# A change to a kernel

A Trainium2 kernel in raw Bass. Each change is traced through the code before it is run; then its result is given, and at the end why.

## The inputs

From the reference program:

~~~python
D_MODEL = 1024
BATCH = 1
SEQ = 1024
DEPTH = 2
DEC_BATCH = 8
DEC_SEQ = 1
PAST_LEN = 2048
PAGE_SIZE = 128
N_EVEN = (DEPTH + 1) // 2
N_ODD = DEPTH // 2
H_A = 4
DK_A = D_MODEL // 8
DV_A = D_MODEL // 8
CONV_A = 4
CHUNK_A = 64
H_B = 8
DH_B = D_MODEL // 16
Q_BLOCK = 128
FORGET_BIAS = 9.0
D_CONV = D_MODEL
CONV_C = 31
N_MEM = 256
H_X = 4
DH_X = D_MODEL // H_X
D_FF = 4 * D_MODEL
EPS = 1e-6
W_QK_A = H_A * DK_A
W_V_A = H_A * DV_A
W_B = H_B * DH_B
W_CONV_A = 2 * W_QK_A + W_V_A
OFF_ZA = W_CONV_A
OFF_AA = OFF_ZA + W_V_A
OFF_BA = OFF_AA + H_A
OFF_QB = OFF_BA + H_A
OFF_KB = OFF_QB + W_B
OFF_VB = OFF_KB + W_B
OFF_FB = OFF_VB + W_B
P_EVEN = OFF_FB + H_B
kernel_name = 'hybrid_gdn_fox_conformer_step'
F32 = jnp.float32
~~~

The reference program's inputs, by name, type and shape:

~~~text
x_prompt: float32 [1, 1024, 1024]
x_sample: float32 [8, 1, 1024]
mem_prompt: float32 [1, 256, 1024]
cache_fox_k: float32 [1, 160, 128, 8, 64]
cache_fox_v: float32 [1, 160, 128, 8, 64]
cache_fox_logf: float32 [1, 160, 128, 8]
page_table: int32 [8, 16]
state_gdn: float32 [1, 8, 4, 128, 128]
state_gdn_conv: float32 [1, 8, 3, 1536]
state_cfm_conv: float32 [1, 8, 30, 1024]
cache_mem_k: float32 [2, 8, 256, 4, 256]
cache_mem_v: float32 [2, 8, 256, 4, 256]
norm_mix: float32 [2, 1024]
w_in_e: float32 [1, 1024, 3600]
conv_a: float32 [1, 4, 1536]
a_log: float32 [1, 4]
dt_bias: float32 [1, 4]
gnorm_a: float32 [1, 128]
b_f: float32 [1, 8]
w_out_e: float32 [1, 1024, 1024]
w_pw1: float32 [1, 1024, 2048]
b_pw1: float32 [1, 2048]
w_dw: float32 [1, 31, 1024]
b_dw: float32 [1, 1024]
ln_g: float32 [1, 1024]
ln_b: float32 [1, 1024]
w_pw2: float32 [1, 1024, 1024]
norm_mem: float32 [2, 1024]
norm_x: float32 [2, 1024]
w_xq: float32 [2, 1024, 1024]
w_xkv: float32 [2, 1024, 2048]
w_xo: float32 [2, 1024, 1024]
norm_f: float32 [2, 1024]
w_up: float32 [2, 1024, 4096]
w_down: float32 [2, 4096, 1024]
norm_out: float32 [1024]
~~~

## The kernel

This version passes the check below. Parts that the changes do not touch are left out, as marked.

~~~python
from contextlib import ExitStack, contextmanager
import concourse.bass as bass
from concourse import mybir
P = 128
D = 1024
KC = D // P
SEQ, NB = 1024, 8
T = SEQ + NB
N3 = T // 3
QT = SEQ // P
PAST, PAGE = 2048, 128
NPG = PAST // PAGE
HA, HB, DHB = 4, 8, 64
HX, DHX, NMEM = 4, 256, 256
# ... lines 15 to 22 left out
AX = mybir.AxisListType
ds = bass.ds
# ... lines 25 to 46 left out
class Steps:
    def __init__(self, eng, sem):
        self.eng, self.sem, self.n, self.at = eng, sem, 0, None
    def link(self, ins):
        self.n += 1
        ins.then_inc(self.sem, 1)
        self.eng.wait_ge(self.sem, self.n if self.at is None else self.at + self.n)
    @contextmanager
    def loop(self, trips, per):
        entry = self.n
        with self.eng.Fori(0, trips) as i:
            self.at, self.n = i * per + entry, 0
            yield i
            assert self.n == per, f"{self.n} linked steps in a round, not {per}"
        self.at, self.n = None, entry + trips * per
def build(nc, xT_in, memT_in, vecs_in, wall, wgate_in, st_gconv_in, st_cconv_in, pages_in, kpool, vpool, fpool, st_gdn,
          cmk, cmv, yT, fkT, fv, flf, gdn_p, gconv, gkeep, gdn_s, cconv, ckeep, mkT, mv):
    ctx = ExitStack()
    with ctx:
        def sb(name, shape, dt=F32):
# ... lines 67 to 69 left out
        xT = sb("xT", [P, KC, T])
        hT = sb("hT", [P, KC, T])
# ... lines 72 to 74 left out
        wk = sb("wk", [P, 8850])
        vec = sb("vec", [P, NVEC])
        ident = sb("ident", [P, P])
# ... lines 78 to 88 left out
        lf = sb("lf", [P, 9, 8])
# ... lines 90 to 92 left out
        pages = wk[0:1, 8550:8550 + NB * NPG].bitcast(I32)
        pagec = sb("pagec", [P, 1], I32)
        ps = ctx.enter_context(nc.psum_tensor("ps", [P, 8, 512], F32))
        def v(name, c=0, n=1):
            return vec[:, VOFF[name][0] + c:VOFF[name][0] + c + n]
        def part(buf, off, *shape):
            n = 1
            for s in shape:
                n *= s
            flat = buf[:, off:off + n]
            if len(shape) == 1:
                return flat
            names = "abcd"[:len(shape)]
            return flat.rearrange(f"p ({' '.join(names)}) -> p {' '.join(names)}",
                                  **{a: s for a, s in zip(names[1:], shape[1:])})
        bigf = big[:, :, :].rearrange("p a b -> p (a b)")
        hTf = hT[:, :, :].rearrange("p a b -> p (a b)")
        aTf = aT[:, :, :].rearrange("p a b -> p (a b)")
        psf = ps[:, :, :].rearrange("p a b -> p (a b)")
# ... lines 112 to 120 left out
        stored = sem("stored")
# ... lines 122 to 125 left out
        S = {}
        def pool_consts(pool):
# ... lines 128 to 140 left out
            for s in range(7):
                b = 1 << s
                half = lev[:, s, :].rearrange("p (k t r) -> p k t r", t=2, r=b)[:, :, 0, :]
# ... lines 144 to 197 left out
        def act_norm(act, n, src, width, wait):
            wait(act)
            for c in range(KC):
                if c >= 2:
                    act.wait_ge(nm_add, 8 * n + c - 1)
                nc.scalar.activation(sq[:, c % 2, 0:width], src[:, c, :], ACT.Square).then_inc(nm_sq, 1)
# ... lines 204 to 213 left out
        def dve_norm(dve, n, src, dst, width, gain, wait_dst=None):
# ... lines 215 to 230 left out
        def pe_product(pe, name, pairs, src, width, wait_src):
            wait_src(pe)
            p0, g0 = PAIR0[name], GROUP0[name]
            cols = [(n * N3, N3) for n in range(3)] if width == T else [(0, width)]
            with pe.Fori(0, pairs) as i:
                for s in range(2):
                    pe.wait_ge(w_loaded[s], i * 16 + 16 * (p0 + 1))
                    for o in range(2):
                        j = 2 * s + o
                        st = (g0 + j) % 2
                        pe.wait_ge(psum_free, i * 4 + (g0 + j - 1))
                        for k in range(KC):
                            for n, (c0, cn) in enumerate(cols):
                                ins = nc.tensor.matmul(ps[:, 3 * st + n, 0:cn], w[:, s, k, o * P:(o + 1) * P],
                                                       src[:, k, c0:c0 + cn], start=(k == 0), stop=(k == KC - 1))
                        ins.then_inc(psum_ready, 1)
        def epilogue(eng, name, pairs, op):
            g0 = GROUP0[name]
            with eng.Fori(0, pairs) as i:
                for j in range(4):
                    eng.wait_ge(psum_ready, i * 4 + (g0 + j + 1))
# ... lines 252 to 254 left out
        def after(*pairs):
            def wait(eng):
                for s, n in pairs:
                    eng.wait_ge(s, n)
            return wait
        def freed(name, pairs):
            return (psum_free, GROUP0[name] + 4 * pairs)
        def store(pool, dst, src):
            n_stored[0] += 1
            pool.dma_start(dst, src).then_inc(stored, 16)
# ... lines 265 to 312 left out
        def act_gates(act):
# ... lines 314 to 319 left out
            for src, dst in ((G_GC, G_E), (G_KD, G_KD), (G_EL, G_EL)):
                nc.scalar.activation(gt[:, :, dst, :], gt[:, :, src, :], ACT.Exp).then_inc(gates_exp, 1)
        def dve_gates(dve):
# ... lines 323 to 326 left out
            bias = v("gate_bias", 0, 16).rearrange("p (a n) -> p a n", a=1).to_broadcast([P, 9, 16])
# ... lines 328 to 370 left out
        NT = 2 * QT
        def blk(n):
            return n // QT, n % QT, (n % QT + 1) * P
        def pe_fox(pe):
            with pe.Fori(0, 4) as i:
# ... lines 376 to 387 left out
                def scores(n):
                    h, t, wd = blk(n)
                    if n >= 2:
                        pe.wait_ge(fox_m, i * NT + (n - 1))
                    for c0 in range(0, wd, 512):
                        cn = min(512, wd - c0)
                        ins = nc.tensor.matmul(psf[:, (n % 2) * 1024 + c0:(n % 2) * 1024 + c0 + cn],
                                               f_q[64 * h:64 * h + 64, t * P:t * P + P],
                                               f_k[64 * h:64 * h + 64, c0:c0 + cn], start=True, stop=True)
                    ins.then_inc(fox_s, 1)
                def turn(n):
                    h, t, wd = blk(n)
                    pe.wait_ge(fox_e, i * NT + (n + 1))
                    if n:
                        pe.wait_ge(fox_ptc, i * NT + n)
# ... lines 403 to 405 left out
                def values(n):
                    h, t, wd = blk(n)
                    pe.wait_ge(fox_ptc, i * NT + (n + 1))
                    if n >= 2:
                        pe.wait_ge(fox_on, i * NT + (n - 1))
                    for kt in range(t + 1):
                        ins = nc.tensor.matmul(ps[:, 6 + n % 2, 0:64], f_pt[:, n % 2, kt * P:kt * P + P],
# ... lines 413 to 423 stand in the diff
                ins.then_inc(fox_ot, 1)
        def act_fox(act):
            act.sem_inc(fox_otc, 1)
            with act.Fori(0, 4) as i:
# ... lines 428 to 438 stand in the diff
                    nc.scalar.activation(f_pt[:, n % 2, 0:wd], psf[:, 2048:2048 + wd], ACT.Copy).then_inc(fox_ptc, 1)
                act.wait_ge(fox_ot, i + 1)
                nc.scalar.activation(aT[:, ds(i + 4, 1), 0:SEQ].rearrange("p a n -> p (a n)"), psf[:, 0:SEQ], ACT.Copy)\
                    .then_inc(fox_otc, 1)
        def pool_fox(pool):
            pool.wait_ge(*freed("q_fox", 1))
# ... lines 445 to 450 left out
        def dve_fox(dve):
            PER = NT * 3
            with S["dve"].loop(4, PER) as i:
                link, vv = S["dve"].link, nc.vector
                def soft(n):
                    h, t, wd = blk(n)
                    dve.wait_ge(fox_s, i * NT + (n + 1))
                    dve.wait_ge(fox_cbc, i * 2 + 2)
                    if n >= 2:
                        dve.wait_ge(fox_pt, i * NT + (n - 1))
                    link(vv.tensor_tensor(f_s[:, n % 2, 0:wd], psf[:, (n % 2) * 1024:(n % 2) * 1024 + wd],
                                          f_neg[:, h, 0:wd], ALU.add))
                    link(vv.tensor_tensor(f_s[:, n % 2, t * P:wd], f_s[:, n % 2, t * P:wd], neg_qk[:], ALU.add))
                    vv.tensor_reduce(f_st[:, 1, n:n + 1], f_s[:, n % 2, 0:wd], AX.X, ALU.max, negate=True)\
                        .then_inc(fox_m, 1)
                def out(n):
                    h, t, wd = blk(n)
                    dve.wait_ge(fox_o, i * NT + (n + 1))
                    link(vv.reciprocal(f_st[:, 3, n:n + 1], f_st[:, 2, n:n + 1]))
                    if n == 0:
                        dve.wait_ge(fox_otc, i + 1)
# ... lines 472 to 498 stand in the diff
            pool.wait_ge(fox_otc, 5)
            for n, src in ((0, qf), (1, kf)):
                dst = (s_q, s_k)[n]
                nc.gpsimd.tensor_copy(dst, src[:, :, SEQ:T]).then_inc(fs["small"], 1)
            pool.wait_ge(in_loaded, 80)
# ... lines 504 to 525 stand in the diff
                                          s_lft.rearrange("p (t h) -> p h t", h=HB)[:, h, :], ident[:])
            ins.then_inc(fs["lft"], 1)
            pe.wait_ge(fs["lftot"], 1)
            pe.wait_ge(fs["lfc"], 1)
            for h in range(HB):
                to = psf[:, 2048 + h * P:2048 + (h + 1) * P]
                nc.tensor.matmul(to, later[:], s_lf[:, h, :], start=True, stop=False)
                nc.tensor.matmul(to, s_tot[:, h:h + 1].to_broadcast([P, P]), page_later[:], start=False, stop=True)
            for h in range(HB):
# ... lines 535 to 551 stand in the diff
            nc.tensor.matmul(ps[:, 3, 0:64], s_mc[0:64, :].to_broadcast([64, P]), ident[0:64, 0:64], start=True, stop=True)\
                .then_inc(fs["mb"], 1)
# ... lines 554 to 626 stand in the diff
            link(vv.tensor_tensor(s_mb, ps[:, 3, 0:64].rearrange("p (b h) -> p b h", h=HB), s_sn, ALU.max))
            mb = s_mb.rearrange("p b (a h) -> p b a h", a=1).to_broadcast([P, NB, NPG, HB])
            link(vv.tensor_tensor(s_sn, s_sn, s_mb, ALU.subtract))
            vv.tensor_tensor(s_sc, s_sc, mb, ALU.subtract).then_inc(fs["sh"], 1)
            dve.wait_ge(fs["ex"], 1)
            vv.tensor_reduce(s_sum, s_sc.rearrange("p b g h -> p b h g"), AX.X, ALU.add).then_inc(fs["sum"], 1)
            dve.wait_ge(fs["ex"], 2)
            dve.wait_ge(fs["tot"], 1)
            link(vv.tensor_tensor(s_rs, ps[:, 2, 128:192].rearrange("p (b h) -> p b h", h=HB), s_sn, ALU.add))
# ... lines 636 to 657 stand in the diff
            g0 = GROUP0["conv"]
            act.wait_ge(conv_pad, 1)
            with act.Fori(0, 3) as i:
                for j in range(4):
                    st = (g0 + j) % 2
                    act.wait_ge(psum_ready, i * 4 + (g0 + j + 1))
                    nc.scalar.activation(c_tail[:, ds(i * 4 + j, 1), :].rearrange("p a n -> p (a n)"),
                                         ps[:, 3 * st + 2, N3 - NB - 3:N3], ACT.Copy)
                    nc.scalar.activation(thirds(c_raw[:, 3:T + 3]), psum_set(st), ACT.Copy).then_inc(psum_free, 1)
                    act.wait_ge(conv_done, i * 4 + (j + 1))
                    chunk = big[:, ds(i * 4 + j, 1), :].rearrange("p a n -> p (a n)")
                    nc.scalar.activation(chunk, chunk, ACT.Silu).then_inc(conv_silu, 1)
        def dve_conv(dve):
# ... lines 671 to 677 stand in the diff
                    chunk = big[:, ds(i * 4 + j, 1), :].rearrange("p a n -> p (a n)")
                    for t in range(CA):
                        tap = vec[:, ds(i * 16 + (w0 + 4 * j + t), 1)]
                        row = c_st[:, ds(i * 4 + j, 1), t, :].rearrange("p a n -> p (a n)") if t < 3 else c_raw[:, SEQ + 3:]
                        if t == 0:
                            link(vv.tensor_scalar(chunk[:, SEQ:T], row, tap, None, ALU.mult))
                            link(vv.tensor_scalar(chunk[:, 0:SEQ], c_raw[:, 0:SEQ], tap, None, ALU.mult))
                            continue
                        link(vv.scalar_tensor_tensor(out=chunk[:, SEQ:T], in0=row, scalar=tap, in1=chunk[:, SEQ:T],
                                                     op0=ALU.mult, op1=ALU.add))
                        ins = vv.scalar_tensor_tensor(out=chunk[:, 0:SEQ], in0=c_raw[:, t:t + SEQ], scalar=tap,
                                                      in1=chunk[:, 0:SEQ], op0=ALU.mult, op1=ALU.add)
# ... lines 690 to 695 stand in the diff
        def act_squares(act, src, heads, scale):
            n0 = l2_n[0]
            for h in range(heads):
                if h >= 2:
                    act.wait_ge(l2_ps, n0 + h - 1)
                nc.scalar.activation(sq[:, h % 2, :], src[:, h, :], ACT.Square).then_inc(l2_sq, 1)
# ... lines 702 to 720 left out
        gd = {n: sem("gd_" + n) for n in ("st", "bc", "n", "p", "dt", "ex", "kt", "vt", "kb", "lt", "l", "lc", "ed",
# ... lines 722 to 733 left out
        def per_token(kind):
            return cst[:, :, kind, :].rearrange("p a (h n) -> p a h n", n=1).to_broadcast([P, 2, HA, P])
        def split(ap):
            return ap.rearrange("p (a h) n -> p a h n", a=2)
        def over8(m):
            return m.rearrange("p (a n) -> p a n", a=1).to_broadcast([P, 2 * HA, P])
# ... lines 740 to 746 stand in the diff
                    .then_inc(gd["st"], 1)
                pool.wait_ge(gd["kt"], i + 1)
# ... lines 749 to 751 left out
                for s in range(1, 7):
                    if s == 1:
                        pool.wait_ge(gd["ed"], i * 7 + 1)
# ... lines 755 to 760 stand in the diff
                for x in xs:
                    ins = op(x)
                ins.then_inc(gd[done], 1)
            with pe.Fori(0, QT // 2) as i:
# ... lines 765 to 774 left out
                each(lambda x: nc.tensor.transpose(P67[:, x, :], vS[:, x, :], ident[:]), "vt")
                pe.wait_ge(gd["lt"], i + 1)
                each(lambda x: nc.tensor.transpose(P01[:, x, :], LT[:, x, :], ident[:]), "l")
                for s in range(1, 7):
# ... lines 779 to 789 stand in the diff
                    mm(P01[:, x, :], E_[:, x, :], vb[:, x, :], start=True, stop=True)
                each(lambda x: mm(P23[:, x, :], kbg[:, x, :], E_[:, x, :], start=True, stop=True), "u")
                pe.wait_ge(gd["uc"], i * 2 + 2)
                for a in range(2):
                    hs = range(4 * a, 4 * a + 4)
                    pe.wait_ge(gd["s"], i * 2 + (a + 1))
# ... lines 796 to 801 stand in the diff
                        ins = mm(P45[:, 4 + x % 4, :], vn[:, x, :], AT[:, x, :], start=False, stop=True)
                    ins.then_inc(gd["o"], 1)
        def act_gdn(act):
            act.sem_inc(gd["oc"], 1)
            with act.Fori(0, QT // 2) as i:
                act.wait_ge(gd["p"], i * 4 + 2)
                nc.scalar.activation(ktok, P67, ACT.Copy).then_inc(gd["kt"], 1)
                act.wait_ge(gd["dt"], i + 1)
                nc.scalar.activation(DT, DT, ACT.Exp).then_inc(gd["ex"], 1)
                act.wait_ge(gd["l"], i + 1)
                nc.scalar.activation(L_, P01, ACT.Copy).then_inc(gd["lc"], 1)
# ... lines 813 to 818 stand in the diff
                for a in range(2):
                    act.wait_ge(gd["o"], i * 2 + (a + 1))
                    nc.scalar.activation(big[:, 8:12, ds(i * 256 + a * P, P)], P45[:, 4:8, :], ACT.Copy)\
                        .then_inc(gd["oc"], 1)
        def dve_gdn(dve):
# ... lines 824 to 827 left out
            with S["dve"].loop(QT // 2, 16) as i:
# ... lines 829 to 843 left out
                dve.wait_ge(gd["ex"], i + 1)
# ... lines 845 to 854 left out
                vv.tensor_tensor(D_, over8(ident[:, :]), D_, ALU.subtract).then_inc(gd["ed"], 1)
# ... lines 856 to 874 left out
        NS = HA * NB
# ... lines 876 to 908 left out
        def dve_gdn_rows(dve):
# ... lines 910 to 920 left out
            pr = ps[:, 6, 0:2 * NS].rearrange("p (h b t) -> p h b t", b=NB, t=2)
# ... lines 922 to 924 left out
            vv.tensor_tensor(cols[:, 8:12], g_qk, pr[:, :, :, 1], ALU.add).then_inc(gs["vn"], 1)
# ... lines 926 to 969 left out
        xa = {n: sem("xa_" + n) for n in ("mem", "kd", "vd", "q", "qs", "s", "m", "e", "p", "t", "tc", "o", "oc", "col",
# ... lines 971 to 993 left out
        def pool_cross(pool, l, norm_mem):
            pool.dma_start(m_raw, memT_in).then_inc(xa["mem"], 16)
            pool.wait_ge(*freed(f"mk{l}", 2))
            store(pool, mkT[l].rearrange("(c p) m -> p c m", p=P), m_k)
            pool.wait_ge(*freed(f"mv{l}", 2))
            store(pool, mv[l].rearrange("(t p) n -> p t n", p=P), m_v)
            pool.wait_ge(*freed(f"xq{l}", 2))
# ... lines 1001 to 1004 left out
            def ring_loop(src, done, used):
                with pool.Fori(0, NB // 2) as r:
                    for s in range(2):
                        pool.wait_ge(xa["free"], r * 2 + (16 * l + used + s + 1))
                        pool.dma_start(x_ring[:, s], src[l, ds(r * 2 + s, 1)].rearrange("a (t p) n -> p (a t) n", p=P))\
                            .then_inc(xa[f"{done}{s}"], 16)
            ring_loop(cmk, "ring", 0)
            ring_loop(cmv, "vr", NB)
        def pe_cross(pe, l):
            mm = nc.tensor.matmul
            def scores(r, e):
                pe.wait_ge(xa["qs"], r * 2 + (8 * l + e + 1))
                pe.wait_ge(xa["e"], r * 2 + (8 * l + e + 1))
                for h in range(HX):
                    for c in range(2):
                        ins = mm(psf[:, e * 1024 + h * 256:e * 1024 + h * 256 + 256], x_q[:, e, 2 * h + c, :],
                                 m_k[:, 2 * h + c, :], start=(c == 0), stop=(c == 1))
                ins.then_inc(xa["s"], 1)
# ... lines 1023 to 1037 left out
            pe.wait_ge(*freed(f"xq{l}", 2))
# ... lines 1039 to 1050 left out
            nc.tensor.transpose(ps[0:32, 2, 0:P], r_mx.rearrange("p b h -> p (b h)"), ident[:]).then_inc(xa["mt"], 1)
# ... lines 1052 to 1056 left out
            pe.wait_ge(xa["pr"], l + 1)
            with pe.Fori(0, NB // 2) as r:
                for s in range(2):
                    pe.wait_ge(xa[f"vr{s}"], r * 16 + 16 * (4 * l + 1))
                    pe.wait_ge(xa["pvc"], r * 2 + (8 * l + s + 1))
# ... lines 1062 to 1066 left out
                    ins.then_inc(xa["pv"], 1)
            pe.wait_ge(xa["pvc"], 8 * l + 2 + NB)
        def act_cross(act, l):
            if l == 0:
                for k, n in (("e", 2), ("tc", 1), ("oc", 2), ("pvc", 2)):
                    act.sem_inc(xa[k], n)
            with act.Fori(0, 4) as r:
# ... lines 1074 to 1079 left out
                for e in range(2):
# ... lines 1081 to 1084 left out
                    nc.scalar.activation(hT[:, :, ds(r * 256 + e * P, P)], psf[:, 3072:4096].rearrange("p (c n) -> p c n", n=P),
                                         ACT.Copy).then_inc(xa["oc"], 1)
            with act.Fori(0, NB) as b:
                act.wait_ge(xa["qbc"], b + (8 * l + 1))
                nc.scalar.activation(r_col, aT[:, :, ds(b + SEQ, 1)].rearrange("p c a -> p (c a)"), ACT.Copy)\
                    .then_inc(xa["col"], 1)
                act.wait_ge(xa["qb"], b + (8 * l + 1))
                nc.scalar.activation(r_qb, psf[:, 0:D], ACT.Copy).then_inc(xa["q"], 1)
            act.wait_ge(xa["sh"], l + 1)
            nc.scalar.activation(r_sc, r_sc, ACT.Exp).then_inc(xa["ex"], 1)
            with act.Fori(0, NB // 2) as r:
                for s in range(2):
                    act.wait_ge(xa["pv"], r * 2 + (8 * l + s + 1))
                    nc.scalar.activation(hT[:, :, ds(r * 2 + (SEQ + s), 1)].rearrange("p c a -> p (c a)"),
                                         ps[:, 4 + s, 0:KC], ACT.Copy).then_inc(xa["pvc"], 1)
        def dve_cross(dve, l):
            vv = nc.vector
            with S["dve"].loop(4, 2) as r:
                link = S["dve"].link
                for e in range(2):
                    dve.wait_ge(xa["s"], r * 2 + (8 * l + e + 1))
                    vv.tensor_reduce(x_st[:, e, 0, :], psf[:, e * 1024:e * 1024 + 1024].rearrange("p (h n) -> p h n", h=HX),
                                     AX.X, ALU.max, negate=True).then_inc(xa["m"], 1)
                for e in range(2):
                    dve.wait_ge(xa["e"], r * 2 + (8 * l + e + 3))
                    link(vv.reciprocal(x_st[:, e, 2, :], x_st[:, e, 1, :]))
                    rs = x_st[:, e, 2, :].rearrange("p (h n) -> p h n", n=1).to_broadcast([P, HX, NMEM])
                    vv.tensor_tensor(x_p[:, e], x_p[:, e], rs, ALU.mult).then_inc(xa["p"], 1)
            link = S["dve"].link
            dve.wait_ge(xa["oc"], 8 * l + 10)
            if l == 0:
                dve.sem_inc(xa["qbc"], 1)
                dve.sem_inc(xa["free"], 2)
            with S["dve"].loop(NB // 2, 2) as r:
                link = S["dve"].link
                for s in range(2):
                    dve.wait_ge(xa["q"], r * 2 + (8 * l + s + 1))
                    dve.wait_ge(xa[f"ring{s}"], r * 16 + 16 * (4 * l + 1))
                    dve.wait_ge(xa["qbc"], r * 2 + (8 * l + s + 1))
                    link(vv.tensor_tensor(r_prod, x_ring[:, s], r_qb.rearrange("p (a n) -> p a n", a=1).to_broadcast([P, 2, D]),
                                          ALU.mult))
                    dve.sem_inc(xa["free"], 1)
                    vv.tensor_reduce(r_sc[:, ds(r * 2 + s, 1), :, :].rearrange("p a m h -> p (a m h)"),
                                     r_prod.rearrange("p m (h n) -> p (m h) n", n=DHX), AX.X, ALU.add).then_inc(xa["qbc"], 1)
            link = S["dve"].link
            dve.wait_ge(xa["qbc"], 8 * l + 9)
            vv.tensor_reduce(r_mx, r_sc.rearrange("p b m h -> p b h m"), AX.X, ALU.max).then_inc(xa["mx"], 1)
            dve.wait_ge(xa["mt"], l + 1)
            vv.tensor_reduce(r_mc[0:32, :], ps[0:32, 2, 0:P], AX.X, ALU.max).then_inc(xa["mc"], 1)
            dve.wait_ge(xa["mb"], l + 1)
# ... lines 1135 to 1137 left out
            vv.tensor_tensor(r_sc, r_sc, over_mem(r_mb), ALU.subtract).then_inc(xa["sh"], 1)
            dve.wait_ge(xa["ex"], l + 1)
            vv.tensor_reduce(r_sum, r_sc.rearrange("p b m h -> p b h m"), AX.X, ALU.add).then_inc(xa["sum"], 1)
            dve.wait_ge(xa["tot"], l + 1)
            link(vv.reciprocal(r_rs, ps[:, 2, 128:160].rearrange("p (b h) -> p b h", h=HX)))
            vv.tensor_tensor(r_sc, r_sc, over_mem(r_rs), ALU.mult).then_inc(xa["pr"], 1)
            with dve.Fori(0, NB) as b:
                dve.wait_ge(xa["pv"], b + (8 * l + 1))
                dve.sem_inc(xa["free"], 1)
# ... lines 1147 to 1168 left out
        cm = {n: sem("cm_" + n) for n in ("pad", "st", "glu", "sg", "out", "sum", "ps", "mean", "bc", "cp", "xc", "silu")}
# ... lines 1170 to 1175 left out
        def pool_conformer(pool):
            pool.wait_ge(*freed("xo0", 2))
# ... lines 1178 to 1180 left out
        def act_pw1(act):
# ... lines 1182 to 1186 left out
            with act.Fori(0, 4) as i:
                for j in range(4):
# ... lines 1189 to 1193 left out
                    else:
                        act.wait_ge(cm["glu"], i * 2 + (j - 1))
                        nc.scalar.activation(thirds(d_sg[:, j - 2, :]), psum_set((g0 + j) % 2), ACT.Sigmoid,
                                             bias=vec[:, ds(i * 2 + (b0 + 8 + j - 2), 1)]).then_inc(psum_free, 1)
        def dve_conformer(dve):
            vv, g0 = nc.vector, GROUP0["pw1"]
            w0, bd = VOFF["w_dw"][0], VOFF["b_dw"][0]
            dve.sem_inc(cm["glu"], 2)
            dve.wait_ge(cm["st"], 16)
            with S["dve"].loop(4, 2 * 34) as i:
                link = S["dve"].link
                for j in range(2):
# ... lines 1206 to 1213 left out
                    bias = vec[:, ds(c + bd, 1)]
# ... lines 1215 to 1234 left out
            ins.then_inc(cm["sum"], 1)
# ... lines 1236 to 1238 left out
        def pe_mean(pe):
            pe.wait_ge(cm["sum"], 1)
# ... lines 1241 to 1249 left out
        def act_mean(act):
            act.wait_ge(cm["ps"], 1)
            nc.scalar.activation(sm[:, 0:9], ps[:, 6, 0:9], ACT.Copy, scale=1.0 / D).then_inc(cm["mean"], 1)
            act.wait_ge(cm["bc"], 1)
            nc.scalar.activation(rbc, psf[:, 0:T], ACT.Copy).then_inc(cm["cp"], 1)
        def act_swish(act):
            for c in range(KC):
                act.wait_ge(nm_out, 40 + c + 1)
                nc.scalar.activation(hT[:, c, :], hT[:, c, :], ACT.Silu, bias=v("ln_b", c)).then_inc(cm["silu"], 1)
# ... lines 1259 to 1272 left out
        def _(pool):
            S["pool"] = Steps(pool, pool_steps)
            pool_consts(pool)
            pool_fox(pool)
            store(pool, fkT.rearrange("(c p) t -> p c t", p=P), kf)
            store(pool, fv[0:SEQ, :].rearrange("(t p) n -> p t n", p=P), vf)
            store(pool, fv[SEQ:T, :], vs)
# ... lines 1280 to 1291 stand in the diff
            pool.wait_ge(gn["u"], 4)
            pool_cross(pool, 0, 1)
            pool_conformer(pool)
            pool.wait_ge(cm["out"], 8)
            store(pool, cconv, glu[:, :, GW - (CC - 1) - NB:GW])
            pool.wait_ge(stored, 16 * n_stored[0])
# ... lines 1298 to 1300 left out
            pool.wait_ge(stored, 16 * n_stored[0])
        @block.scalar
        def _(act):
            S["act"] = Steps(act, act_steps)
            act.wait_ge(consts_ready, 1)
            act_norm(act, 0, xT, T, after((in_loaded, 80)))
            act_values(act)
            epilogue(act, "k_fox", 1, copy_to(kf))
            epilogue(act, "q_fox", 1, copy_to(qf, float(DHB) ** -0.5))
            act_gates(act)
            act_fox(act)
# ... lines 1312 to 1317 stand in the diff
            act.wait_ge(gs["vn"], 1)
            act_squares(act, big[:, 8:12, :], HA, 1.0 / P)
            def cross(l):
                act_norm(act, M_NORM[l], m_raw, NMEM, after((xa["mem"], 16 * (l + 1))))
                act_memory(act, l)
                act_norm(act, X_NORM[l], xT, T, after())
# ... lines 1324 to 1340 left out
        def _(dve):
            S["dve"] = Steps(dve, dve_steps)
            dve.wait_ge(consts_ready, 1)
            dve_norm(dve, 0, xT, hT, T, "norm_mix0")
            dve_gates(dve)
# ... lines 1346 to 1356 stand in the diff
                dve_cross(dve, l)
                residual(dve, f"xo{l}", 2)
            def mlp(l):
                dve_norm(dve, F_NORM[l], xT, hT, T, f"norm_f{l}")
# ... lines 1361 to 1372 left out
        def _(pe):
            pe.wait_ge(consts_ready, 1)
            pe_norm(pe, 0, T)
            pe_values(pe)
            pe_product(pe, "k_fox", 1, hT, T, after())
            pe_product(pe, "q_fox", 1, hT, T, after())
# ... lines 1379 to 1386 stand in the diff
            pe_head_norm(pe)
            pe_product(pe, "out", 2, aT, T, after((gn["u"], HA), (fs["out"], 2)))
            def cross(l):
                pe_norm(pe, M_NORM[l], NMEM)
                pe_product(pe, f"mk{l}", 2, m_n, NMEM, after((nm_out, 8 * (M_NORM[l] + 1))))
                pe_mem_values(pe, l)
                pe.wait_ge(*freed(f"mv{l}", 2))
# ... lines 1394 to 1479 left out
~~~

## The check

Each version is built for the chip and then run in the instruction-level simulator with its race detector on. The run must end, and the outputs must be finite and agree with the reference within bounds. A version can fail by a data race, a semaphore race, a deadlock, NaN or inf, wrong values, a read of memory that it has not written, or a refusal by the build. The simulator fills memory that was never written with NaN and refuses most reads of bytes that still belong to an earlier tile.

## Change 1, to the kernel above

~~~diff
--- before.py
+++ after.py
@@ -413,11 +413,14 @@
                                                vf[:, kt, ds(i * P + h * 64, 64)], start=(kt == 0), stop=(kt == t))
                     ins.then_inc(fox_o, 1)
                 scores(0)
+                scores(1)
                 for n in range(NT):
-                    if n + 1 < NT:
-                        scores(n + 1)
                     turn(n)
-                    values(n)
+                    if n + 2 < NT:
+                        scores(n + 2)
+                    if n:
+                        values(n - 1)
+                values(NT - 1)
                 pe.wait_ge(fox_on, i * NT + NT)
                 for t in range(QT):
                     ins = nc.tensor.transpose(psf[:, t * P:t * P + P], f_o[:, t, :], ident[:])
@@ -428,11 +431,16 @@
                 for h in range(2):
                     act.wait_ge(fox_cb, i * 2 + (h + 1))
                     nc.scalar.activation(f_neg[:, h, :], psf[:, 0:SEQ], ACT.Copy, scale=-1.0).then_inc(fox_cbc, 1)
-                for n in range(NT):
+                def exps(n):
                     h, t, wd = blk(n)
                     act.wait_ge(fox_m, i * NT + (n + 1))
                     nc.scalar.activation(f_s[:, n % 2, 0:wd], f_s[:, n % 2, 0:wd], ACT.Exp, bias=f_st[:, 1, n:n + 1],
                                          accum_out=f_st[:, 2, n:n + 1]).then_inc(fox_e, 1)
+                exps(0)
+                for n in range(NT):
+                    if n + 1 < NT:
+                        exps(n + 1)
+                    h, t, wd = blk(n)
                     act.wait_ge(fox_pt, i * NT + (n + 1))
                     if n >= 2:
                         act.wait_ge(fox_o, i * NT + (n - 1))
@@ -472,27 +480,32 @@
                     vv.tensor_scalar(f_o[:, t, h * 64:h * 64 + 64], ps[:, 6 + n % 2, 0:64],
                                      f_st[:, 3, n:n + 1], None, ALU.mult).then_inc(fox_on, 1)
                 soft(0)
+                soft(1)
                 for n in range(NT):
-                    if n + 1 < NT:
-                        soft(n + 1)
-                    out(n)
-        fs_names = ("small", "turned", "lf", "lft", "lftot", "lfc", "bias", "col", "qb", "qc", "ring0", "ring1", "free", "sc",
-                    "snp", "sn", "mx", "mt", "mc", "mb", "sh", "ex", "sum", "tot", "pr", "vring0", "vring1", "pv", "pvc", "out")
+                    if n + 2 < NT:
+                        soft(n + 2)
+                    if n:
+                        out(n - 1)
+                out(NT - 1)
+        fs_names = ("small", "turned", "lf", "lft", "lftot", "lfc", "bias", "biasc", "qb", "qbc", "ring0", "ring1", "free",
+                    "snp", "snc", "back", "sn", "mx", "mt", "mc", "mb", "sh", "ex", "sum", "tot", "pr", "vring0", "vring1", "pvc", "out")
         fs = {n: sem("fs_" + n) for n in fs_names}
-        s_ring = part(aTf, 0, 2, 4, 512)
-        s_q, s_k, s_v = (part(wk, 7000 + 32 * n, 4, NB) for n in range(3))
-        s_qb = part(wk, 0, 512)
+        xTf = xT[:, :, :].rearrange("p a b -> p (a b)")
+        s_ring = part(xTf, 0, 2, 4, 512)
+        s_qb = part(xTf, 4096, NB, 512)
+        s_pr = part(xTf, 4096, NB, NPG, HB)
+        s_o = part(xTf, 5120, NB, 8)
+        s_pv = part(xTf, 5184, 4, NB)
+        s_sn = part(xTf, 8192, NB, HB)
+        s_q, s_k, s_v = (part(wk, o, 4, NB) for o in (6240, 6272, 7768))
         s_prod = part(wk, 512, 2048)
         s_sc = part(wk, 2560, NB, NPG, HB)
         s_lft = part(wk, 3584, 1024)
         s_lf = part(wk, 4608, HB, P)
         s_tot = part(wk, 5632, HB)
-        s_col = part(wk, 5640, 4)
         s_qk = part(wk, 5648, 32)
-        s_sn, s_mx, s_mb, s_sum, s_rs, s_cq = (part(wk, 5700 + 64 * n, NB, HB) for n in range(6))
+        s_mx, s_mb, s_sum, s_rs, s_cq = (part(wk, 5764 + 64 * n, NB, HB) for n in range(5))
         s_mc = part(wk, 6100, 1)
-        s_o = part(wk, 6104, NB, 8)
-        s_pv = part(wk, 6200, 4, NB)
         def heads_even_odd(ap, odd):
             return ap.rearrange("p b (c t) -> p t c b", t=2)[:, odd]
         def pool_fox_rows(pool):
@@ -504,22 +517,36 @@
             pool.indirect_dma_start(out=s_lft, out_offset=None, in_=fpool.rearrange("g t h -> g (t h)"),
                                     in_offset=bass.IndirectOffsetOnAxis(ap=pagec[:, 0:1].bitcast(mybir.dt.uint32), axis=0))\
                 .then_inc(fs["lf"], 16)
-            def page_loop(src, done, used):
-                with pool.Fori(0, 16) as r:
-                    for s in range(2):
-                        pool.wait_ge(fs["free"], r * 2 + (s + 1 + used))
-                        for g in range(4):
-                            pg = pool.value_load(pages[0:1, ds(r * 8 + (4 * s + g), 1)], min_val=0,
-                                                 max_val=src.shape[0] - 1)
-                            pool.dma_start(s_ring[:, s, g, :], src[ds(pg, 1)].rearrange("a p n -> p (a n)"))\
-                                .then_inc(fs[f"{done}{s}"], 16)
-            page_loop(kpool, "ring", 0)
-            page_loop(vpool, "vring", 32)
+        def load_pages(eng, src, r, s, done):
+            for g in range(4):
+                pg = eng.value_load(pages[0:1, ds(r * 8 + (4 * s + g), 1)], min_val=0, max_val=src.shape[0] - 1)
+                eng.dma_start(s_ring[:, s, g, :], src[ds(pg, 1)].rearrange("a p n -> p (a n)"))\
+                    .then_inc(fs[f"{done}{s}"], 16)
+        def pool_key_pages(pool):
+            with pool.Fori(0, 16) as r:
+                for s in range(2):
+                    pool.wait_ge(fs["free"], r * 2 + (s + 1))
+                    load_pages(pool, kpool, r, s, "ring")
+        def pool_value_pages(pool, i, u):
+            for s in range(2):
+                pool.wait_ge(fs["free"], i * 8 + (2 * u + s + 33))
+                load_pages(pool, vpool, i * 4 + u, s, "vring")
         def pe_fox_rows(pe):
             pe.wait_ge(fox_otc, 5)
+            pe.wait_ge(fs["small"], 2)
+            def queries(half):
+                for b in range(4):
+                    for c in range(4):
+                        ins = nc.tensor.matmul(ps[:, b, c * P:(c + 1) * P],
+                                               s_q[:, c, 4 * half + b:4 * half + b + 1].to_broadcast([P, P]), ident[:],
+                                               start=True, stop=True)
+                ins.then_inc(fs["qb"], 1)
+            queries(0)
             for c in range(4):
                 ins = nc.tensor.transpose(ps[:, 7, c * NB:(c + 1) * NB], vs[:, c * P:(c + 1) * P], ident[0:NB, 0:NB])
             ins.then_inc(fs["turned"], 1)
+            pe.wait_ge(fs["qbc"], 1)
+            queries(1)
             pe.wait_ge(fs["lf"], 16)
             for h in range(HB):
                 ins = nc.tensor.transpose(psf[:, 2048 + h * P:2048 + (h + 1) * P],
@@ -535,17 +562,16 @@
                 ins = nc.tensor.matmul(ps[:, 6, h * NB:(h + 1) * NB], lf[:, QT, h:h + 1].to_broadcast([P, P]),
                                        ident[:, P - NB:P], start=True, stop=True)
             ins.then_inc(fs["bias"], 1)
-            with pe.Fori(0, NB) as b:
-                pe.wait_ge(fs["col"], b + 1)
-                for c in range(4):
-                    ins = nc.tensor.matmul(ps[:, 0, c * P:(c + 1) * P], s_col[:, c:c + 1].to_broadcast([P, P]), ident[:],
-                                           start=True, stop=True)
-                ins.then_inc(fs["qb"], 1)
             pe.wait_ge(fs["snp"], 1)
+            pe.wait_ge(fs["qbc"], 2)
             for t in range(2):
                 ins = nc.tensor.matmul(ps[:, 1 + 2 * t, 0:32], ones[64 * t:64 * t + 64, :], s_qk[64 * t:64 * t + 64, :],
                                        start=True, stop=True)
             ins.then_inc(fs["sn"], 1)
+            pe.wait_ge(fs["biasc"], 2)
+            pe.wait_ge(fs["snc"], 1)
+        def pe_fox_soft(pe):
+            pe.wait_ge(*freed("z", 1))
             pe.wait_ge(fs["mx"], 1)
             nc.tensor.transpose(ps[0:64, 2, 0:P], s_mx.rearrange("p b h -> p (b h)"), ident[:]).then_inc(fs["mt"], 1)
             pe.wait_ge(fs["mc"], 1)
@@ -554,73 +580,67 @@
             pe.wait_ge(fs["sum"], 1)
             nc.tensor.matmul(ps[:, 2, 128:192], ones[:], s_sum.rearrange("p b h -> p (b h)"), start=True, stop=True)\
                 .then_inc(fs["tot"], 1)
-            pe.wait_ge(fs["pr"], 1)
-            with pe.Fori(0, 4) as r:
-                for e in range(2):
-                    pe.wait_ge(fs["pvc"], r * 2 + (e + 1))
-                    for q in range(4):
-                        pe.wait_ge(fs[f"vring{q % 2}"], r * 256 + 64 * (2 * e + q // 2 + 1))
-                        for g in range(4):
-                            pg = 4 * q + g
-                            for c in range(4):
-                                ins = nc.tensor.matmul(
-                                    ps[:, e, 2 * c:2 * c + 2], s_ring[:, q % 2, g, c * P:(c + 1) * P],
-                                    s_sc[:, ds(r * 2 + e, 1), pg, 2 * c:2 * c + 2].rearrange("p a h -> p (a h)"),
-                                    start=(pg == 0 and c == 0), stop=(pg == NPG - 1), skip_group_check=True)
-                        ins.then_inc(fs["pv"], 1)
+        def pe_fox_values(pe, i, e, q):
+            pe.wait_ge(fs[f"vring{q % 2}"], i * 256 + 64 * (2 * e + q // 2 + 1))
+            for g in range(4):
+                pg = 4 * q + g
+                for c in range(4):
+                    ins = nc.tensor.matmul(ps[:, 6 + e, 2 * c:2 * c + 2], s_ring[:, q % 2, g, c * P:(c + 1) * P],
+                                           s_pr[:, ds(i * 2 + e, 1), pg, 2 * c:2 * c + 2].rearrange("p a h -> p (a h)"),
+                                           start=(pg == 0 and c == 0), stop=(pg == NPG - 1), skip_group_check=True)
+            ins.then_inc(fs["free"], 1)
         def act_fox_rows(act):
+            act.wait_ge(fs["qb"], 1)
+            nc.scalar.activation(s_qb[:, 0:4, :], ps[:, 0:4, :], ACT.Copy).then_inc(fs["qbc"], 1)
             act.wait_ge(fs["lft"], 1)
             nc.scalar.activation(s_lf.rearrange("p h t -> p (h t)"), psf[:, 2048:3072], ACT.Copy).then_inc(fs["lfc"], 1)
-            act.wait_ge(fs["small"], 2)
-            link = S["act"].link
-            with act.Fori(0, NB) as b:
-                act.wait_ge(fs["qc"], b + 1)
-                nc.scalar.activation(s_col, s_q[:, :, ds(b, 1)].rearrange("p c a -> p (c a)"), ACT.Copy)\
-                    .then_inc(fs["col"], 1)
-                act.wait_ge(fs["qb"], b + 1)
-                nc.scalar.activation(s_qb, ps[:, 0, :], ACT.Copy).then_inc(fs["sc"], 1)
+            act.wait_ge(fs["qb"], 2)
+            nc.scalar.activation(s_qb[:, 4:8, :], ps[:, 0:4, :], ACT.Copy).then_inc(fs["qbc"], 1)
+            act.wait_ge(fs["bias"], 1)
+            act.wait_ge(fs["lftot"], 1)
+            nc.scalar.activation(s_lft, psf[:, 2048:3072], ACT.Copy).then_inc(fs["biasc"], 1)
+            nc.scalar.activation(s_cq, ps[:, 6, 0:64].rearrange("p (h b) -> p b h", b=NB), ACT.Copy).then_inc(fs["biasc"], 1)
+        def act_fox_soft(act):
             act.wait_ge(fs["sh"], 1)
             nc.scalar.activation(s_sc, s_sc, ACT.Exp).then_inc(fs["ex"], 1)
             nc.scalar.activation(s_sn, s_sn, ACT.Exp).then_inc(fs["ex"], 1)
-            act.sem_inc(fs["pvc"], 2)
-            with act.Fori(0, 4) as r:
-                for e in range(2):
-                    act.wait_ge(fs["pv"], r * 8 + (4 * (e + 1)))
-                    nc.scalar.activation(s_o[:, ds(r * 2 + e, 1), :].rearrange("p a n -> p (a n)"), ps[:, e, 0:8], ACT.Copy)\
-                        .then_inc(fs["pvc"], 1)
+        def act_fox_values(act, i, e):
+            act.wait_ge(fs["free"], i * 8 + (4 * e + 38))
+            nc.scalar.activation(s_o[:, ds(i * 2 + e, 1), :].rearrange("p a n -> p (a n)"), ps[:, 6 + e, 0:8], ACT.Copy)\
+                .then_inc(fs["pvc"], 1)
         def dve_fox_rows(dve):
             link, vv = S["dve"].link, nc.vector
             dve.wait_ge(fs["turned"], 1)
             link(vv.tensor_copy(s_v, ps[:, 7, 0:32].rearrange("p (c b) -> p c b", b=NB)))
-            dve.wait_ge(fs["lf"], 16)
-            vv.tensor_reduce(s_tot, s_lft.rearrange("p (t h) -> p h t", h=HB), AX.X, ALU.add).then_inc(fs["lftot"], 1)
             dve.wait_ge(fs["small"], 2)
             vv.tensor_tensor(s_qk, s_q.rearrange("p c b -> p (c b)"), s_k.rearrange("p c b -> p (c b)"), ALU.mult)\
                 .then_inc(fs["snp"], 1)
-            dve.sem_inc(fs["qc"], 1)
-            dve.sem_inc(fs["free"], 2)
-            with S["dve"].loop(NB, 4) as b:
-                link = S["dve"].link
-                dve.wait_ge(fs["sc"], b + 1)
-                for q in range(4):
-                    dve.wait_ge(fs[f"ring{q % 2}"], b * 128 + 64 * (q // 2 + 1))
-                    dve.wait_ge(fs["free"], b * 4 + (q + 2))
-                    link(vv.tensor_tensor(s_prod.rearrange("p (g n) -> p g n", g=4), s_ring[:, q % 2, :, :],
-                                          s_qb.rearrange("p (a n) -> p a n", a=1).to_broadcast([P, 4, 512]), ALU.mult))
-                    vv.tensor_reduce(s_sc[:, ds(b, 1), 4 * q:4 * q + 4, :].rearrange("p a g h -> p (a g h)"),
-                                     s_prod.rearrange("p (x n) -> p x n", n=DHB), AX.X, ALU.add).then_inc(fs["free"], 1)
-                dve.sem_inc(fs["qc"], 1)
-            link = S["dve"].link
-            dve.wait_ge(fs["bias"], 1)
+            dve.wait_ge(fs["lf"], 16)
+            vv.tensor_reduce(s_tot, s_lft.rearrange("p (t h) -> p h t", h=HB), AX.X, ALU.add).then_inc(fs["lftot"], 1)
+            dve.wait_ge(fs["sn"], 1)
+            for t in range(2):
+                ins = vv.tensor_copy(heads_even_odd(s_sn, t), ps[:, 1 + 2 * t, 0:32].rearrange("p (c b) -> p c b", b=NB))
+                if t == 0:
+                    link(ins)
+            ins.then_inc(fs["snc"], 1)
+        def dve_key_scores(dve, i, j, link):
+            vv = nc.vector
+            for s in range(2):
+                q = 2 * (j % 2) + s
+                dve.wait_ge(fs[f"ring{s}"], i * 256 + 64 * (j + 1))
+                dve.wait_ge(fs["free"], i * 8 + (2 * j + s + 2))
+                link(vv.tensor_tensor(s_prod.rearrange("p (g n) -> p g n", g=4), s_ring[:, s, :, :],
+                                      s_qb[:, ds(i * 2 + j // 2, 1), :].to_broadcast([P, 4, 512]), ALU.mult))
+                vv.tensor_reduce(s_sc[:, ds(i * 2 + j // 2, 1), 4 * q:4 * q + 4, :].rearrange("p a g h -> p (a g h)"),
+                                 s_prod.rearrange("p (x n) -> p x n", n=DHB), AX.X, ALU.add).then_inc(fs["free"], 1)
+        def dve_fox_soft(dve):
+            link, vv = S["dve"].link, nc.vector
             dve.wait_ge(fs["free"], 34)
-            link(vv.tensor_copy(s_cq, ps[:, 6, 0:64].rearrange("p (h b) -> p b h", b=NB)))
-            link(vv.tensor_tensor(s_sc, s_sc, psf[:, 2048:3072].rearrange("p (h b g) -> p b g h", h=HB, b=NB), ALU.add))
+            dve.wait_ge(fs["biasc"], 2)
+            link(vv.tensor_tensor(s_sc, s_sc, s_lft.rearrange("p (h b g) -> p b g h", h=HB, b=NB), ALU.add))
             cq = s_cq.rearrange("p b (a h) -> p b a h", a=1).to_broadcast([P, NB, NPG, HB])
             link(vv.tensor_tensor(s_sc, s_sc, cq, ALU.add))
             vv.tensor_reduce(s_mx, s_sc.rearrange("p b g h -> p b h g"), AX.X, ALU.max).then_inc(fs["mx"], 1)
-            dve.wait_ge(fs["sn"], 1)
-            for t in range(2):
-                link(vv.tensor_copy(heads_even_odd(s_sn, t), ps[:, 1 + 2 * t, 0:32].rearrange("p (c b) -> p c b", b=NB)))
             dve.wait_ge(fs["mt"], 1)
             vv.tensor_reduce(s_mc[0:64, :], ps[0:64, 2, 0:P], AX.X, ALU.max).then_inc(fs["mc"], 1)
             dve.wait_ge(fs["mb"], 1)
@@ -636,22 +656,22 @@
             link(vv.reciprocal(s_rs, s_rs))
             link(vv.tensor_tensor(s_sn, s_sn, s_rs, ALU.mult))
             rs = s_rs.rearrange("p b (a h) -> p b a h", a=1).to_broadcast([P, NB, NPG, HB])
-            vv.tensor_tensor(s_sc, s_sc, rs, ALU.mult).then_inc(fs["pr"], 1)
-            with dve.Fori(0, 32) as r:
-                dve.wait_ge(fs["pv"], r + 1)
-                dve.sem_inc(fs["free"], 1)
-            dve.wait_ge(fs["pvc"], 2 + NB)
+            vv.tensor_tensor(s_pr, s_sc, rs, ALU.mult).then_inc(fs["pr"], 1)
+        def dve_fox_out(dve):
+            link, vv = S["dve"].link, nc.vector
+            dve.wait_ge(fs["pvc"], NB)
             for t in range(2):
                 half = slice(64 * t, 64 * t + 64)
                 link(vv.tensor_tensor(s_pv[half], s_v[half], heads_even_odd(s_sn, t)[half], ALU.mult))
                 vv.tensor_tensor(aT[half, 4:8, SEQ:T], s_pv[half], s_o.rearrange("p b (c t) -> p t c b", t=2)[half, t],
                                  ALU.add).then_inc(fs["out"], 1)
         conv_done, conv_st, conv_pad, conv_silu = (sem("conv_" + n) for n in ("done", "st", "pad", "silu"))
-        c_raw = part(wk, 0, T + 3)
+        c_raw = part(wk, 6400, T + 3)
         c_tail = part(wk, 7800, 12, 3 + NB)
         c_st = part(wk, 7932, 12, 3, NB)
         def pool_conv(pool):
-            pool.wait_ge(fs["out"], 2)
+            pool.wait_ge(stored, 16 * 5)
+            pool.wait_ge(fs["turned"], 1)
             nc.gpsimd.memset(c_raw[:, 0:3], 0.0).then_inc(conv_pad, 1)
             pool.dma_start(c_st, st_gconv_in).then_inc(conv_st, 16)
         def act_conv(act):
@@ -671,7 +691,9 @@
             vv, g0, w0 = nc.vector, GROUP0["conv"], VOFF["conv_a"][0]
             dve.wait_ge(stored, 16 * 5)
             dve.wait_ge(conv_st, 16)
-            with S["dve"].loop(3, 4 * 7) as i:
+            dve.wait_ge(fs["qbc"], 2)
+            dve.sem_inc(fs["free"], 2)
+            with S["dve"].loop(3, 4 * 9) as i:
                 link = S["dve"].link
                 for j in range(4):
                     dve.wait_ge(psum_free, i * 4 + (g0 + j + 1))
@@ -690,6 +712,9 @@
                         if t < 3:
                             link(ins)
                     ins.then_inc(conv_done, 1)
+                    dve_key_scores(dve, i, j, link)
+            for j in range(4):
+                dve_key_scores(dve, 3, j, S["dve"].link)
         l2_sq, l2_ps, l2_rt = sem("l2_sq"), sem("l2_ps"), sem("l2_rt")
         l2_n = [0]
         l_st, l_rc = part(wk, 2100, 72), part(wk, 2180, 72)
@@ -740,7 +765,9 @@
         def pool_gdn(pool):
             pool.wait_ge(*freed("z", 1))
             pool.wait_ge(l2_rt, 2)
+            pool.wait_ge(fs["pr"], 1)
             with pool.Fori(0, QT // 2) as i:
+                pool_value_pages(pool, i, 0)
                 pool.wait_ge(gd["s"], i * 2 + 1)
                 nc.gpsimd.tensor_copy(cst, gt[:, ds(i * 2, 2), :, :]).then_inc(gd["st"], 1)
                 nc.gpsimd.tensor_copy(split(vS), big[:, 8:12, ds(i * 256, 256)].rearrange("p h (a n) -> p a h n", a=2))\
@@ -755,6 +782,9 @@
                     elif s >= 3:
                         pool.wait_ge(gd["x"], i * 6 + (s - 2))
                     nc.gpsimd.tensor_tensor(B_[s % 2], L_, over8(lev[:, s, :]), ALU.mult).then_inc(gd["b"], 1)
+                    if s in (3, 4, 5):
+                        pool_value_pages(pool, i, s - 2)
+        V_AT = {1: ((0, 0), (0, 1)), 2: ((0, 2), (0, 3)), 3: ((1, 0), (1, 1)), 4: ((1, 2), (1, 3))}
         def pe_gdn(pe):
             mm = nc.tensor.matmul
             def each(op, done, xs=range(2 * HA)):
@@ -779,11 +809,15 @@
                     pe.wait_ge(gd["b"], i * 6 + s)
                     pe.wait_ge(gd["ed"], i * 7 + s)
                     each(lambda x: mm(P01[:, x, :], B_[s % 2][:, x, :], E_[:, x, :], start=True, stop=True), "x")
+                    if s in V_AT:
+                        pe_fox_values(pe, i, *V_AT[s][0])
                     pe.wait_ge(gd["xc"], i * 6 + s)
                     if s < 6:
                         for x in range(2 * HA):
                             mm(P45[:, x, :], X_[:, x, :], D_[:, x, :], start=True, stop=True)
                     each(lambda x: mm(P23[:, x, :], D_[:, x, :], X_[:, x, :], start=True, stop=True), "e")
+                    if s in V_AT:
+                        pe_fox_values(pe, i, *V_AT[s][1])
                 pe.wait_ge(gd["ed"], i * 7 + 7)
                 pe.wait_ge(gd["kb"], i * 2 + 2)
                 for x in range(2 * HA):
@@ -796,6 +830,7 @@
                     each(lambda x: mm(P45[:, x % 4, :], wT[:, x, :], S_[:, x % 4, :], start=True, stop=True), "ws", hs)
                     pe.wait_ge(gd["vn"], i * 2 + (a + 1))
                     pe.wait_ge(gd["oc"], i * 2 + (a + 1))
+                    pe.wait_ge(fs["pvc"], i * 2 + 2)
                     for x in hs:
                         mm(P67[:, x % 4, :], kd[:, x, :], vn[:, x, :], start=True, stop=True)
                         mm(P45[:, 4 + x % 4, :], S_[:, x % 4, :], qg[:, x, :], start=True, stop=False)
@@ -813,6 +848,10 @@
                 for s in range(1, 7):
                     act.wait_ge(gd["x"], i * 6 + s)
                     nc.scalar.activation(X_, P01, ACT.Copy).then_inc(gd["xc"], 1)
+                    if s == 3:
+                        act_fox_values(act, i, 0)
+                    if s == 5:
+                        act_fox_values(act, i, 1)
                 act.wait_ge(gd["u"], i + 1)
                 nc.scalar.activation(u_, P01, ACT.Copy).then_inc(gd["uc"], 1)
                 nc.scalar.activation(wT, P23, ACT.Copy).then_inc(gd["uc"], 1)
@@ -1280,12 +1319,15 @@
             store(pool, flf[0:SEQ, :].rearrange("(t p) n -> p t n", p=P), lf[:, 0:QT, :])
             store(pool, flf[SEQ:T, :], lf[P - NB:P, QT, :])
             pool_fox_rows(pool)
+            pool_conv(pool)
+            pool_key_pages(pool)
+            pool.wait_ge(conv_silu, 12)
             store(pool, gkeep, st_gconv_in.rearrange("p c j b -> p c (j b)")[:, :, NB:])
             store(pool, ckeep.rearrange("p c (b j) -> p c b j", b=NB), st_cconv_in[:, :, :, 1:])
-            pool_conv(pool)
-            pool.wait_ge(conv_silu, 12)
             store(pool, gconv, c_tail)
             pool_gdn(pool)
+            pool.wait_ge(fs["out"], 2)
+            pool.dma_start(xT[:], xT_in).then_inc(fs["back"], 16)
             pool_gdn_rows(pool)
             pool.wait_ge(gs["out"], 1)
             store(pool, gdn_s, st.rearrange("p b h n -> p (b h) n"))
@@ -1312,6 +1354,7 @@
             act_fox_rows(act)
             act_conv(act)
             epilogue(act, "z", 1, lambda i, j, st: nc.scalar.activation(at_chunk(aT, i * 4 + j), psum_set(st), ACT.Silu))
+            act_fox_soft(act)
             act_squares(act, big, 8, 1.0)
             act_gdn(act)
             l2_n[0] = 8
@@ -1346,11 +1389,15 @@
             dve_fox(dve)
             dve_fox_rows(dve)
             dve_conv(dve)
+            dve_fox_soft(dve)
             dve_norm_gates(dve)
             dve_gdn(dve)
+            dve_fox_out(dve)
             dve_gdn_rows(dve)
             dve_head_norm(dve)
             def cross(l):
+                if l == 0:
+                    dve.wait_ge(fs["back"], 16)
                 residual(dve, ("out", "pw2")[l], 2)
                 dve_norm(dve, M_NORM[l], m_raw, m_n, NMEM, f"norm_mem{l}")
                 dve_norm(dve, X_NORM[l], xT, hT, T, f"norm_x{l}")
@@ -1379,8 +1426,9 @@
             pe_gates(pe)
             pe_fox(pe)
             pe_fox_rows(pe)
-            pe_product(pe, "conv", 3, hT, T, after((fs["pvc"], 2 + NB)))
+            pe_product(pe, "conv", 3, hT, T, after())
             pe_product(pe, "z", 1, hT, T, after())
+            pe_fox_soft(pe)
             pe_squares(pe, 0, 8)
             pe_gdn(pe)
             pe_gdn_rows(pe)
~~~

### Trace

1. Hunks in order.
 - `pe_fox`, `act_fox`, `dve_fox`: scores run two tiles ahead, values and `out` one behind; touches `f_s`, `f_pt`, banks 0-7, `fox_*`.
 - Names: ring, queries, `s_pr`, `s_o`, `s_pv`, `s_sn` go into `xTf`; `s_q`, `s_k`, `s_v`, `c_raw` move inside `wk`.
 - `pool_fox_rows` split: key pages during conv, value pages during GDN.
 - `pe/act/dve_fox_rows`: queries in two halves, `qbc`, `biasc`, `snc`; `_soft`, `_values`, `_out` split off.
 - `pool_conv`, `dve_conv`: new waits, key scores per chunk, 36 links.
 - GDN on Pool, PE, Act: value pages, matmuls in banks 6/7, `pvc`.
 - Main programs: order, `xT` reload, `back`.

2. Can the new fox order lock? PE issues scores 0, 1, turn 0, scores 2, turn 1, scores 3, values 0, turn 2. Act issues exps 0, exps 1, copy 0, exps 2, copy 1. DVE issues soft 0, 1, 2, soft 3, out 0.
 - scores(2) needs `fox_m` 1, from soft 0. soft(2) needs `fox_s` 3 and `fox_pt` 1, both already issued by PE.
 - Act's copy 2 needs `fox_o` 1; values(0) precedes turn(2).
 - Middle, n=8: turn 8 needs `fox_e` 9 and `fox_ptc` 8; values(7) needs `fox_ptc` 8 and `fox_on` 6, and out(5) sits in DVE round 6, after soft(8), whose scores PE issued in its round 6.
 - Last: values(15) needs `fox_ptc` 16 and `fox_on` 14, while out(13) is in DVE round 14. No cycle.

3. Are its buffers safe? soft(n) overwrites `f_s[n%2]` only after `fox_pt` n-1, that is turn(n-2). The copy into `f_pt[n%2]` waits `fox_o` n-1, that is values(n-2). Single-buffered banks 4-5 are held by `fox_ptc` n in `turn`. Across trips, `fox_on` NT, `fox_ot` and `fox_otc` drain everything. Links stay 2 plus 1 per tile, matching `PER = NT * 3`.

4. Do the row buffers fit? `xTf` has 8·1032 = 8256 columns: ring 0-4096, `s_qb` 4096-8192, `s_sn` 8192-8256. `s_pr` (4096-5120), `s_o` and `s_pv` reuse `s_qb` after its last reader, because `free` reaches 34 before `dve_fox_soft` proceeds. In `wk`: `s_cq` ends 6084, `s_mc` 6100, queries 6240-6304, `c_raw` 6400-7435, `s_v` 7768-7800, `c_tail` from 7800. `s_prod`, `s_sc`, `s_lft` do not meet `c_raw`. Where `vs` lies is left out; `pool_conv` waits for both its store (`stored` 80) and its transpose (`turned`).

5. Row prologue. queries(0) fills banks 0-3 after `fox_otc` 5 and `small` 2; Act copies, `qbc` 1; queries(1) waits for that. Act's second copy gives `qbc` 2, which PE awaits before `sn` writes banks 1 and 3. Each query gives out[m,n] = s_q[n], and the pieces take disjoint columns of one bank. Act overwrites `s_lft` only after `lftot` (DVE's read) and `bias` (after PE's transposes). PE waits `biasc` 2 and `snc` 1 before conv writes banks 0-5. The removed `pvc` wait before conv guarded banks 0-1, which values no longer use.

6. The second `s_sn` copy has no link, only `snc`. Its first DVE reader follows `mb`, which PE issues after waiting `snc`, so this read-after-write is fenced.

7. Key scores. Pool waits `free` ≥ m+1 and DVE ≥ m+2 for tile m. DVE adds 2, so m=0 and 1 load at once; m=2 needs 3, the reduce of tile 0, whose linked multiply has read the slot. m=31 waits 33, and the total is 34. Ring count at i=3, j=3 is 768+256 = 1024 = 16·64. Batch i·2+j//2 and q=2(j%2)+s match page r·8+4s+g. Links: conv 2+2+2+1 = 7, plus 2 = 9, times 4 chunks matches `4 * 9`; the tail links outside the loop.

8. Does this hold up conv? Act waits `conv_done`, DVE waits the ring, Pool waits only `free`; Pool waits `conv_silu` 12 after all key pages, which need DVE's key scores, in the conv loop and in the tail. That closes.

9. Value pages. Pool waits `pr`, then `free` 33/34, already met. PE tiles 0 and 1 at s=1 give 36. At s=2 PE wants u=1; Pool issues it after B for s=3, which needs `x` 1 only, and `free` 35/36. u=2 follows s=4 (`x` 2, issued before the s=2 values) and `free` 37/38; u=3 follows s=5 (`x` 3) and 39/40. Trip i=3 starts at 57/58, equal to 34+24 with tile 23 done. The last `vring` wait is 768+256 = 1024. Act's 38 and 42 are exactly four and eight tiles. DVE's and PE's increments of `free` are separated by `pr`, so no wait can be met by the wrong ones.

10. Bank 6 or 7 in GDN: can values at s=1 overwrite the `vt` transposes in `P67` before they become `vb`? PE waits `kb` only after the s loop, but it waits `lt` and `ed` i·7+1 before the values. The lines making `vb` are left out; the printed Act list has none, GPSIMD cannot touch PSUM, so DVE makes it. Whether it precedes `ed` is not printed; no collision is shown.

11. Later uses of those banks: `P67[:, x % 4]` is bank 6, and PE waits `pvc` i·2+2 first, that is both Act copies. In a bank, one `start` at pg=0, c=0 clears the bits; other columns overwrite, then accumulate, as the Trainium skill states for `first_mm` over a 2 KiB bank. Other GDN groups in the s loop are in banks 0-5.

12. `pe_fox_soft` waits `freed("z", 1)` before bank 2. DVE's read of bank 2 after `tot` could meet `pe_squares`, whose bank is left out.

13. `xT` restore. Every overlay reader ends in `pvc` 8 or DVE order, then `out` 2, then the reload; DVE waits `back` 16 before `residual`. Nothing printed changes `xT` earlier, so reloading the input is right. PE's out product waits `out` 2.

14. `s_v` and `pages` must now survive GDN, whose `wk` layout is left out; their places, `s_v` beside `c_tail`, itself being stored as GDN starts, and `pages` from 8550, give no sign of overlap. `value_load` now appears 40 times on Pool instead of 16; the Trainium skill does not say how many registers remain.

15. Weighing: no printed line shows a cycle, a miscount or an unordered access. The riskiest new access is the value matmul into bank 6 at s=1, held by PE's `gd["ed"]` wait and released to the state update by `fs["pvc"], i * 2 + 2`. The first closure rests partly on unseen DVE order. A pass is forecast, with a data race as the main alternative.

Verdict before the run: it passes the check (chance of passing: 74 in 100).

### Result

The version passed the check.

## Why change 1 passed

A near version failed with a semaphore race:

~~~text
SemaphoreRace: Pool (I-233) waits for semaphore $106 stored >= 80, which can be met by Pool (I-218) (incremented it to 16), Pool (I-219) (incremented it to 32), Pool (I-220) (incremented it to 48), Pool (I-221) (incremented it to 64), Pool (I-222) (incremented it to 80) and also by Pool (I-220) (incremented it to 48), Pool (I-221) (incremented it to 64), Pool (I-222) (incremented it to 80), Pool (I-230) (incremented it to 96), Pool (I-231) (incremented it to 112): on hardware the wait may pass after either.
~~~

From that version to this one:

~~~diff
--- before.py
+++ after.py
@@ -1320,9 +1320,9 @@
             store(pool, flf[SEQ:T, :], lf[P - NB:P, QT, :])
             pool_fox_rows(pool)
-            store(pool, gkeep, st_gconv_in.rearrange("p c j b -> p c (j b)")[:, :, NB:])
-            store(pool, ckeep.rearrange("p c (b j) -> p c b j", b=NB), st_cconv_in[:, :, :, 1:])
             pool_conv(pool)
             pool_key_pages(pool)
             pool.wait_ge(conv_silu, 12)
+            store(pool, gkeep, st_gconv_in.rearrange("p c j b -> p c (j b)")[:, :, NB:])
+            store(pool, ckeep.rearrange("p c (b j) -> p c b j", b=NB), st_cconv_in[:, :, :, 1:])
             store(pool, gconv, c_tail)
             pool_gdn(pool)
~~~

The place that could most easily have broken is the wait that the change adds to `pool_conv`: `pool.wait_ge(stored, 16 * 5)`. It stands for the five stores of `fkT`, `fv` (two) and `flf` (two), 5·16 = 80.

In the near version the `gkeep` and `ckeep` stores were issued before that wait, on the same `stored`. Seven stores could then raise it to 112. The message lists I-218 to I-222 reaching 80, or I-220, I-221, I-222, I-230 and I-231, and the wait may pass after either. I-230 and I-231, which raise it to 96 and 112, are the two keep stores, the next that Pool issues on `stored` after the five. `memset` on `c_raw` could then run with an earlier store unfinished.

Here both stores follow `pool.wait_ge(conv_silu, 12)`. Pool passes its own `stored` wait before issuing them. DVE's `dve.wait_ge(stored, 16 * 5)` precedes `conv_done`, which Act awaits before `conv_silu`, so it is past too. Only the five stores can make 80.

The message states the rule: a wait must not be meetable by different increments. The Trainium skill says the same of two DMAs in flight on one semaphore. Before the change `pool_conv` waited on `fs["out"]`, so this Pool wait did not exist; the printed lines show nothing that kept the keep stores behind DVE's wait there.

The trace in hindsight. Step 4 cites "`stored` 80" for `pool_conv` but does not count which stores can supply it, so the near version's hazard was not closed. Pool's program order closes it, since the keep stores now follow `pool_conv`. Step 8 names the Pool wait on `conv_silu` 12, which also keeps them behind DVE's wait, but weighs it only against deadlock. Steps 2, 3, 7, 9 and 13 recount correctly: 36 links, `free` 34, `vring` 1024. Steps 4 (`vs`), 10 (`vb`), 12 and 14 rest partly on left-out lines. The pass settles, for the simulator, the bank 6/7 order, `pe_squares`, the `wk` overlaps and the 40 `value_load` calls; no chip run settles them.

To carry over. When a change adds a wait for a fixed total on a shared DMA-completion semaphore, or moves stores around one, list every DMA that can increment it before the wait passes. Allow only those the total counts, and those ordered after the ones it counts.
